# A change to a kernel

A Trainium2 kernel in Tile. Each change is traced through the code before it is run; then its result is given, and at the end why.

## The inputs

From the reference program:

~~~python
D_MODEL = 1024
BATCH = 1
SEQ = 512
DEPTH = 1
HEAD_DIM = 64
N_HEADS = D_MODEL // HEAD_DIM
ML_HEADS = N_HEADS // 4
FOX_HEADS = (N_HEADS - ML_HEADS) // 2
MOBA_HEADS = N_HEADS - ML_HEADS - FOX_HEADS
FOX_W = FOX_HEADS * HEAD_DIM
ML_W = ML_HEADS * HEAD_DIM
MOBA_W = MOBA_HEADS * HEAD_DIM
Q_BLOCK = 128
ML_CHUNK = 64
ML_CONV = 4
MOBA_BLOCK = 256
MOBA_TOPK = 3
ALIBI_MAX = 8.0
D_FF = ((8 * D_MODEL // 3 + 255) // 256) * 256
EPS = 1e-6
SPLIT_SIZES = (FOX_W, FOX_W, FOX_W, FOX_HEADS,
               ML_W, ML_W, ML_W, ML_HEADS, ML_HEADS, ML_W,
               MOBA_W, MOBA_W, MOBA_W)
IN_COLS = sum(SPLIT_SIZES)
kernel_name = 'hybrid_fox_mlstm_moba_block'
_drawn_inputs = setup_inputs
def setup_inputs(seed: int = 0) -> dict:
    key = jax.random.key(seed)
    ks = jax.random.split(key, 22)
    n = jax.random.normal
    f32 = jnp.float32
    return {
        'x': n(ks[0], (BATCH, SEQ, D_MODEL), f32),
        'c': n(ks[1], (BATCH, D_MODEL), f32),
        'w_ada': n(ks[2], (DEPTH, D_MODEL, 6 * D_MODEL), f32) * (0.5 * D_MODEL ** -0.5),
        'b_ada': n(ks[3], (DEPTH, 6 * D_MODEL), f32) * 0.01,
        'norm1_g': 1.0 + 0.02 * n(ks[4], (DEPTH, D_MODEL), f32),
        'norm2_g': 1.0 + 0.02 * n(ks[5], (DEPTH, D_MODEL), f32),
        'w_in': n(ks[6], (DEPTH, D_MODEL, IN_COLS), f32) * D_MODEL ** -0.5,
        'fox_f_bias': 2.0 + 0.1 * n(ks[7], (DEPTH, FOX_HEADS), f32),
        'fox_q_g': 1.0 + 0.02 * n(ks[8], (DEPTH, HEAD_DIM), f32),
        'fox_k_g': 1.0 + 0.02 * n(ks[9], (DEPTH, HEAD_DIM), f32),
        'ml_conv_w': n(ks[10], (DEPTH, ML_CONV, 2 * ML_W), f32) * ML_CONV ** -0.5,
        'ml_conv_b': 0.01 * n(ks[11], (DEPTH, 2 * ML_W), f32),
        'ml_i_bias': 0.1 * n(ks[12], (DEPTH, ML_HEADS), f32),
        'ml_f_bias': 3.0 + 0.1 * n(ks[13], (DEPTH, ML_HEADS), f32),
        'ml_h_g': 1.0 + 0.02 * n(ks[14], (DEPTH, ML_W), f32),
        'moba_q_g': 1.0 + 0.02 * n(ks[15], (DEPTH, HEAD_DIM), f32),
        'moba_k_g': 1.0 + 0.02 * n(ks[16], (DEPTH, HEAD_DIM), f32),
        'w_out': n(ks[17], (DEPTH, D_MODEL, D_MODEL), f32) * D_MODEL ** -0.5,
        'w_gate_up': n(ks[18], (DEPTH, D_MODEL, 2 * D_FF), f32) * D_MODEL ** -0.5,
        'w_down': n(ks[19], (DEPTH, D_FF, D_MODEL), f32) * D_FF ** -0.5,
    }
def setup_inputs(seed=0):
    import zlib
    import numpy as np
    out = dict(_drawn_inputs(seed))
    spreads = {}
    factors = {'b_ada': 5.728,
     'norm1_g': 8.0,
     'norm2_g': 8.0,
     'fox_f_bias': 8.0,
     'fox_q_g': 8.0,
     'fox_k_g': 8.0,
     'ml_conv_b': 64.0,
     'ml_i_bias': 64.0,
     'ml_f_bias': 8.0,
     'ml_h_g': 51.671,
     'moba_q_g': 8.0,
     'moba_k_g': 8.0}
    for name, (base, spread) in spreads.items():
        noise = np.random.default_rng([zlib.crc32(name.encode()), seed]).standard_normal(out[name].shape)
        drawn = base * np.exp(spread * noise) if base else spread * noise
        out[name] = __import__('jax').numpy.asarray(drawn.astype(out[name].dtype))
    for name, factor in factors.items():
        out[name] = (out[name] * factor).astype(out[name].dtype)
    return out
~~~

## The kernel

This version passes the check below.

~~~python
from contextlib import ExitStack
import concourse.bass as bass
import concourse.tile as tile
from concourse import mybir
from concourse.masks import make_identity
from concourse._compat import with_exitstack
F32 = mybir.dt.float32
F32R = mybir.dt.float32r
I32 = mybir.dt.int32
AF = mybir.ActivationFunctionType
ALU = mybir.AluOpType
AX = mybir.AxisListType
PSUM = bass.MemoryType.PSUM
P = 128
SEQ = 512
NT = SEQ // P
D = 1024
NK = D // P
DFF = 2816
NJ = DFF // P
EPS = 1e-6
NPRM = 88
NS = 4
WB = 6
WS = 4
SHK = 6
PRE = 4
FIRST = 12.5
RATE = 1.1
POST = 58
PREP = 4
LAG = 2
ADA0 = 6
OKT = (0, 1, 2, 5, 3, 4)
PTB = 2
SB = 4
BIG = 1e30
SQD = 1
WLG = 2
HFD = ()
ORD = "LWXCST"
OW = 0
OX = 0
OC = 2
OT = 3
FQ, FK, FV, FF = 0, 384, 768, 1152
MQK, MV, MO = 1158, 1670, 1934
BQ, BK, BV = 2190, 2574, 2958
@with_exitstack
def hybrid_block_kernel(
    ctx: ExitStack,
    tc: tile.TileContext,
    x, c, w_ada, b_ada, w_in, ml_h_g, w_out, w_gate_up, w_down, prm, gate_b, alibi, out,
    dbg=None,
):
    nc = tc.nc
    V, S, G, TE, SY = nc.vector, nc.scalar, nc.gpsimd, nc.tensor, nc.sync
    dbg = dbg or {}
    def dump(key, src):
        if key in dbg:
            SY.dma_start(dbg[key], src)
    cp = ctx.enter_context(tc.tile_pool(name="cp", bufs=1))
    ps = ctx.enter_context(tc.tile_pool(name="ps", bufs=1, space=PSUM))
    PSB = {"g": 4, "s": 2, "t": 2}
    def bank(tag, name):
        return ps.tile([P, 512], F32, tag=tag, name=name, bufs=PSB[tag])
    def f32(ap):
        return ap.bitcast(F32)
    ident = cp.tile([P, P], F32, name="ident")
    make_identity(nc, ident)
    ones = cp.tile([P, P], F32, name="ones")
    G.memset(ones, 1.0)
    tri = cp.tile([P, P], F32, name="tri")
    G.memset(tri, 1.0)
    G.affine_select(out=tri, in_=tri, pattern=[[1, P]], compare_op=ALU.is_ge,
                    fill=0.0, base=0, channel_multiplier=-1)
    mask = cp.tile([P, 512], F32, name="mask")
    G.memset(mask, 0.0)
    G.affine_select(out=mask[:, 384:512], in_=mask[:, 384:512], pattern=[[-1, P]],
                    compare_op=ALU.is_ge, fill=BIG, base=0, channel_multiplier=1)
    maskT = cp.tile([P, P], F32, name="maskT")
    G.memset(maskT, 0.0)
    G.affine_select(out=maskT, in_=maskT, pattern=[[1, P]], compare_op=ALU.is_ge,
                    fill=BIG, base=0, channel_multiplier=-1)
    cT = cp.tile([P, 8], F32, name="cT")
    SY.dma_start(cT, c[0].rearrange("(p k) -> p k", k=8))
    prmT = cp.tile([P, NPRM], F32, name="prmT")
    SY.dma_start(prmT, prm)
    gbias = cp.tile([P, 14], F32, name="gbias")
    SY.dma_start(gbias, gate_b.partition_broadcast(P))
    cs = cp.tile([P, 8], F32, name="cs")
    S.activation(cs, cT, AF.Silu)
    b1sc = cp.tile([P, 2, 8], F32, name="b1sc")
    V.tensor_scalar(b1sc[:, 0, :], prmT[:, 8:16], 1.0, None, op0=ALU.add)
    V.tensor_scalar(b1sc[:, 1, :], prmT[:, 32:40], 1.0, None, op0=ALU.add)
    gq8 = cp.tile([P, 2], F32, name="gq8")
    V.tensor_scalar(gq8[:, 0:1], prmT[:, 84:85], -0.125, None, op0=ALU.mult)
    V.tensor_scalar(gq8[:, 1:2], prmT[:, 86:87], -0.125, None, op0=ALU.mult)
    w_ada_v = w_ada[0].rearrange("(p k) n -> p k n", k=8)
    tiny = ctx.enter_context(tc.tile_pool(name="tiny", bufs=2))
    def rsqrt_(y, v, tag):
        shp = list(v.shape)
        sh = tiny.tile(shp, I32, tag=tag + "s", name=tag + "s")
        a = tiny.tile(shp, F32, tag=tag + "a", name=tag + "a")
        b = tiny.tile(shp, F32, tag=tag + "b", name=tag + "b")
        V.tensor_scalar(sh, v.bitcast(I32), 1, None, op0=ALU.logical_shift_right)
        V.tensor_scalar(y.bitcast(I32), sh, -1.0, float(0x5F3759DF), op0=ALU.mult, op1=ALU.add)
        for _ in range(3):
            V.scalar_tensor_tensor(a, y, -0.5, v, op0=ALU.mult, op1=ALU.mult)
            V.tensor_tensor(b, a, y, op=ALU.mult)
            V.scalar_tensor_tensor(y, b, 1.5, y, op0=ALU.add, op1=ALU.mult)
    def mm3(o, ah, al, wh, wl, start, stop):
        TE.matmul(o, ah, wh, start=start, stop=False)
        TE.matmul(o, ah, wl, start=False, stop=False)
        TE.matmul(o, al, wh, start=False, stop=stop)
    g1b = cp.tile([P, D], F32, name="g1b")
    mod2 = cp.tile([P, 2, 8], F32, name="mod2")
    actp = ctx.enter_context(tc.tile_pool(name="actp", bufs=1))
    st = ExitStack()
    def act_tile(name, dt=F32R):
        return actp.tile([P, 512], dt, tag="act", name=name, bufs=26)
    def act_pair(name):
        return act_tile(name + "h"), act_tile(name + "l")
    hnT = [act_pair(f"hn{k}") for k in range(NK)]
    yT = [None] * NK
    qkz = [act_tile(f"qkz{m}", F32) for m in range(4)]
    adp = ctx.enter_context(tc.tile_pool(name="adp", bufs=2))
    wp = ctx.enter_context(tc.tile_pool(name="wp", bufs=WB))
    def wload(src, n, name, lo=None):
        s_ = wp.tile([P, 512], F32, tag="ws", name=name + "s", bufs=WS)
        for a, o in (src if isinstance(src, list) else [(src, 0)]):
            if len(a.shape) == 3:
                w_ = a.shape[1] * a.shape[2]
                SY.dma_start(s_[:, o:o + w_].rearrange("p (a b) -> p a b", a=a.shape[1]), a)
            else:
                SY.dma_start(s_[:, o:o + a.shape[-1]], a)
        h_ = wp.tile([P, 512], F32R, tag="wh", name=name + "h")
        S.activation(h_[:, :n], s_[:, :n], AF.Copy)
        l_ = wp.tile([P, 512], F32R, tag="wl", name=name + "l")
        (lo or V).tensor_tensor(l_[:, :n], s_[:, :n], f32(h_[:, :n]), op=ALU.subtract)
        return h_, l_
    with ExitStack() as s0:
        xp = s0.enter_context(tc.tile_pool(name="xp", bufs=1))
        ap_ = s0.enter_context(tc.tile_pool(name="ap", bufs=2))
        xt = []
        ss = cp.tile([P, NT], F32, name="ss")
        v1 = cp.tile([P, NT], F32, name="v1")
        rs = cp.tile([P, NT], F32, name="rs")
        for t in range(NT):
            xx = xp.tile([P, D], F32, name=f"x{t}")
            SY.dma_start(xx, x[0, t * P:(t + 1) * P, :])
            xt.append(xx)
        for th in (slice(0, 2), slice(2, 4)):
            t0, t1 = th.start, th.start + 1
            sq = [ap_.tile([P, D], F32, tag=f"sq{i}", name=f"sq{t0 + i}", bufs=1) for i in range(2)]
            S.activation(sq[0], xt[t0], AF.Square, accum_out=ss[:, t0:t0 + 1])
            if SQD:
                V.tensor_tensor_reduce(out=sq[1], in0=xt[t1], in1=xt[t1], op0=ALU.mult, op1=ALU.add,
                                       scale=1.0, scalar=0.0, accum_out=ss[:, t1:t1 + 1])
            else:
                S.activation(sq[1], xt[t1], AF.Square, accum_out=ss[:, t1:t1 + 1])
            V.tensor_scalar(v1[:, th], ss[:, th], 1.0 / D, EPS, op0=ALU.mult, op1=ALU.add)
            rsqrt_(rs[:, th], v1[:, th], "n4")
            V.tensor_scalar(xt[t0], xt[t0], rs[:, t0:t1], None, op0=ALU.mult)
            S.activation(xt[t1], xt[t1], AF.Copy, scale=rs[:, t1:t1 + 1])
        gT = [bank("g", f"gT{m}") for m in range(4)]
        box = {}
        def st_load(kc):
            asc = ap_.tile([P, 8, P], F32, tag="asc", name=f"asc{kc}", bufs=4)
            SY.dma_start(asc, w_ada_v[:, :, D + kc * P:D + kc * P + P])
            ash = ap_.tile([P, 8, P], F32, tag="ash", name=f"ash{kc}", bufs=4)
            SY.dma_start(ash, w_ada_v[:, :, kc * P:kc * P + P])
            box["a", kc] = asc, ash
        def st_sum(kc):
            asc, ash = box["a", kc]
            a1 = ap_.tile([P, P], F32, tag="a1", name=f"a1{kc}")
            a2 = ap_.tile([P, P], F32, tag="a2", name=f"a2{kc}")
            V.tensor_scalar(a1, asc[:, 0, :], cs[:, 0:1], None, op0=ALU.mult)
            S.activation(a2, ash[:, 0, :], AF.Copy, scale=cs[:, 0:1])
            for k in range(1, 8):
                V.scalar_tensor_tensor(a1, asc[:, k, :], cs[:, k:k + 1], a1, op0=ALU.mult, op1=ALU.add)
                if k < SHK:
                    S.activation(ash[:, k, :], ash[:, k, :], AF.Copy, scale=cs[:, k:k + 1])
                    G.tensor_tensor(a2, a2, ash[:, k, :], op=ALU.add)
            box["s", kc] = a1, a2
        def st_w(kc):
            box["w", kc] = wload(w_in[0, kc * P:(kc + 1) * P, MQK:MQK + 512], 512, f"w0{kc}",
                                 G if kc % 4 < WLG else V)
        def st_px(kc):
            px = bank("s", f"px{kc}")
            for t in range(NT):
                TE.transpose(px[:, t * P:(t + 1) * P], xt[t][:, kc * P:(kc + 1) * P], ident)
            box["px", kc] = px
        def st_mod(kc):
            asc, ash = box["a", kc]
            a1, a2 = box["s", kc]
            pc = bank("t", f"pc{kc}")
            for k in range(SHK, 8):
                TE.matmul(pc[:, 1:2], ash[:, k, :], cs[:, k:k + 1], start=k == SHK, stop=False)
            TE.matmul(pc[:, 1:2], a2, ones[:, 0:1], start=SHK == 8, stop=True)
            TE.matmul(pc[:, 0:1], a1, ones[:, 0:1], start=True, stop=True)
            m1 = ap_.tile([P, 2], F32, tag="m1", name=f"m1{kc}")
            V.scalar_tensor_tensor(m1[:, 0:1], pc[:, 0:1], b1sc[:, 0, kc:kc + 1],
                                   prmT[:, 48 + kc:49 + kc], op0=ALU.add, op1=ALU.mult)
            V.tensor_tensor(m1[:, 1:2], pc[:, 1:2], prmT[:, kc:kc + 1], op=ALU.add)
            px = box["px", kc]
            hf = ap_.tile([P, 512], F32, tag="hf", name=f"hf{kc}", bufs=2)
            if kc % 8 in HFD:
                V.tensor_scalar(hf, px, m1[:, 0:1], m1[:, 1:2], op0=ALU.mult, op1=ALU.add)
            else:
                S.activation(hf, px, AF.Identity, scale=m1[:, 0:1], bias=m1[:, 1:2])
            hh, hl = hnT[kc]
            S.activation(hh, hf, AF.Copy)
            V.tensor_tensor(hl, hf, f32(hh), op=ALU.subtract)
        def st_T(kc):
            hh, hl = hnT[kc]
            wh, wl = box["w", kc]
            for part in ((wh, hh), (wl, hh), (wh, hl)):
                for m in range(4):
                    ms = slice(m * P, (m + 1) * P)
                    TE.matmul(gT[m], part[0][:, ms], part[1], start=kc == 0 and part[0] is wh and part[1] is hh,
                              stop=kc == NK - 1 and part[1] is hl)
        stages = {"L": (st_load, 0), "S": (st_sum, 0), "W": (st_w, OW), "X": (st_px, OX),
                  "C": (st_mod, OC), "T": (st_T, OT)}
        for i in range(NK + 4):
            for ch in ORD:
                f, off = stages[ch]
                if 0 <= i - off < NK:
                    f(i - off)
        for m in range(4):
            w3 = prmT[:, 76 + m:77 + m]
            cb = prmT[:, 80 + m:81 + m]
            gs_ = ap_.tile([P, 512], F32, tag="gs", name=f"gs{m}", bufs=4)
            if m % 2:
                V.tensor_copy(gs_, gT[m])
            else:
                S.activation(gs_, gT[m], AF.Copy)
            cy = ap_.tile([P, 512], F32, tag="cy", name=f"cy{m}", bufs=4)
            S.activation(cy, gs_, AF.Identity, scale=w3, bias=cb)
            for d in (1, 2, 3):
                wt = prmT[:, 64 + 4 * (3 - d) + m:65 + 4 * (3 - d) + m]
                V.scalar_tensor_tensor(cy[:, d:512], gs_[:, 0:512 - d], wt, cy[:, d:512],
                                       op0=ALU.mult, op1=ALU.add)
            S.activation(qkz[m], cy, AF.Silu)
    for m in range(4):
        dump(f"qkz{m}", qkz[m])
    hp = st.enter_context(tc.tile_pool(name="hp", bufs=1, reuse_waits="tile"))
    steps = []
    def add_group(name, kts, srcf, n, lhs, after):
        box = {}
        def load(kt):
            box["w", kt] = wload(srcf(kt), n, f"{name}w{kt}", G if kt % 2 else V)
        def half(kt, hb):
            if kt == kts[0]:
                for t in (2 * hb, 2 * hb + 1):
                    box[t] = bank("g", f"{name}{t}")
            wh, wl = box["w", kt]
            ah, al = lhs(kt)
            for t in (2 * hb, 2 * hb + 1):
                tsl = slice(t * P, (t + 1) * P)
                mm3(box[t][:, :n], ah[:, tsl], al[:, tsl], wh[:, :n], wl[:, :n],
                    kt == kts[0], kt == kts[-1])
            if kt == kts[-1] and hb == 1:
                after([box[t] for t in range(NT)])
        for kt in kts:
            steps.append((lambda kt=kt: load(kt), lambda hb, kt=kt: half(kt, hb)))
    KTS = list(range(NK))
    def hn(kt):
        return hnT[kt]
    Vm = [hp.tile([P, NT, 2, 130], F32R, tag="V", name=f"Vm{i}", bufs=4) for i in range(2)]
    for i in range(2):
        G.memset(f32(Vm[i][:, :, :, 128:130]), 1.0)
    gt = hp.tile([P, NT, 14], F32, name="gt")
    ng = [P, NT, 10]
    Fc = hp.tile(ng, F32, name="Fc")
    ar = hp.tile(ng, F32, name="ar")
    em = hp.tile([P, NT, 4], F32, name="em")
    RW = hp.tile([P, 512], F32R, name="RW")
    G.memset(f32(RW[0:64, :]), 0.0)
    sel = hp.tile([64, 4, P], F32R, name="sel")
    AL = hp.tile([64, 512], F32R, name="AL")
    def row_constants():
        self_ = hp.tile([P, 512], F32, tag="P1", name="self_", bufs=SB)[0:64, :]
        sv = self_.rearrange("p (h e) -> p h e", h=4)
        G.memset(self_, 1.0)
        for r0 in (0, 32):
            for sg_ in (1, -1):
                G.affine_select(out=sv[r0:r0 + 32], in_=sv[r0:r0 + 32], pattern=[[sg_, 4], [0, P]],
                                compare_op=ALU.is_ge, fill=0.0, base=0, channel_multiplier=-sg_)
        V.tensor_copy(sel, sv)
        al = hp.tile([P, 512], F32, tag="P1", name="al", bufs=SB)
        SY.dma_start(al[0:6, :], alibi)
        S.activation(AL[0:6, :], al[0:6, :], AF.Copy)
        V.tensor_tensor(AL[32:38, :], al[0:6, :], f32(AL[0:6, :]), op=ALU.subtract)
    def after_a(pA):
        for t in range(NT):
            V.tensor_tensor(gt[:, t, :], pA[t][:, 256:270], gbias, op=ALU.add)
        for t in range(NT):
            for i in range(2):
                src = pA[t][:, i * P:(i + 1) * P].rearrange("p (h e) -> p h e", h=2)
                S.activation(Vm[i][:, t, :, 0:64], src, AF.Copy)
                V.tensor_tensor(Vm[i][:, t, :, 64:128], src, f32(Vm[i][:, t, :, 0:64]), op=ALU.subtract)
    def gates_1():
        fx = gt[:, :, 4:14]
        lf, u_, z_, z2, pl = (hp.tile(ng, F32, name=n) for n in ("lf", "u_", "z_", "z2", "pl"))
        V.scalar_tensor_tensor(u_, fx, -1.0, fx, op0=ALU.mult, op1=ALU.max)
        S.activation(u_, u_, AF.Exp, scale=-1.0)
        V.tensor_scalar(z_, u_, 2.0, None, op0=ALU.add)
        V.reciprocal(z_, z_)
        V.tensor_tensor(z_, z_, u_, op=ALU.mult)
        V.tensor_tensor(z2, z_, z_, op=ALU.mult)
        V.tensor_scalar(pl, z2, 1.0 / 17.0, None, op0=ALU.mult)
        for kk in range(7, 0, -1):
            V.scalar_tensor_tensor(pl, pl, 1.0 / (2 * kk + 1), z2, op0=ALU.add, op1=ALU.mult)
        V.scalar_tensor_tensor(pl, pl, 1.0, z_, op0=ALU.add, op1=ALU.mult)
        V.tensor_scalar(lf, fx, 0.0, None, op0=ALU.min)
        V.scalar_tensor_tensor(lf, pl, -2.0, lf, op0=ALU.mult, op1=ALU.add)
        pre = hp.tile([P, 2, 10], F32, name="pre")
        V.tensor_tensor(pre[:, 0, :], lf[:, 0, :], lf[:, 1, :], op=ALU.add)
        V.tensor_tensor(pre[:, 1, :], pre[:, 0, :], lf[:, 2, :], op=ALU.add)
        return lf, pre
    def gates_2(lf, pre):
        pF = bank("t", "pF")
        for t in range(NT):
            o = pF[:, t * 10:(t + 1) * 10]
            TE.matmul(o, tri, lf[:, t, :], start=True, stop=t == 0)
            if t:
                TE.matmul(o, ones, lf[:, 0, :] if t == 1 else pre[:, t - 2, :], start=False, stop=True)
        V.tensor_copy(Fc, pF[:, 0:40].rearrange("p (t g) -> p t g", t=NT))
        V.tensor_tensor(ar[:, :, 0:4], gt[:, :, 0:4], Fc[:, :, 0:4], op=ALU.subtract)
        V.tensor_copy(ar[:, :, 4:10], Fc[:, :, 4:10])
    def gates_3():
        pR = bank("t", "pR")
        for t in range(NT):
            TE.transpose(pR[0:10, t * P:(t + 1) * P], ar[:, t, :], ident)
        rr = hp.tile([P, 512], F32, tag="P1", name="rr", bufs=SB)
        V.tensor_copy(rr[0:10, :], pR[0:10, :])
        Mr = hp.tile([P, 512], F32, tag="P1", name="Mr", bufs=SB)[0:4, :]
        V.tensor_tensor_scan(Mr, rr[0:4, :], rr[0:4, :], 0.0, op0=ALU.max, op1=ALU.max)
        S.activation(RW[0:4, :], Mr, AF.Copy)
        V.tensor_tensor(RW[32:36, :], Mr, f32(RW[0:4, :]), op=ALU.subtract)
        S.activation(RW[64:74, :], rr[0:10, :], AF.Copy)
        rh = hp.tile([P, 512], F32, tag="P1", name="rh", bufs=SB)
        V.tensor_copy(rh[0:10, :], f32(RW[64:74, :]))
        V.tensor_tensor(RW[96:106, :], rr[0:10, :], rh[0:10, :], op=ALU.subtract)
        return Mr
    def gates_4(Mr):
        pM = bank("t", "pM")
        for t in range(NT):
            TE.transpose(pM[:, t * 4:(t + 1) * 4], Mr[:, t * P:(t + 1) * P], ident[0:4, 0:4])
        V.tensor_tensor(em, Fc[:, :, 0:4], pM[:, 0:16].rearrange("p (t g) -> p t g", t=NT), op=ALU.add)
        S.activation(em, em, AF.Exp, scale=-1.0)
    def ada_half(c0, name, bias):
        acc = adp.tile([P, 512], F32, tag="aacc", name=name, bufs=1)
        for k in range(8):
            s_ = adp.tile([P, 512], F32, tag="ast", name=f"{name}s{k}", bufs=2)
            SY.dma_start(s_, w_ada_v[:, k, c0:c0 + 512])
            if k == 0:
                V.tensor_scalar(acc, s_, cs[:, 0:1], None, op0=ALU.mult)
            else:
                V.scalar_tensor_tensor(acc, s_, cs[:, k:k + 1], acc, op0=ALU.mult, op1=ALU.add)
            yield
        if bias:
            s_ = adp.tile([P, 512], F32, tag="ast", name=f"{name}b", bufs=2)
            SY.dma_start(s_[0:1, :], b_ada[:, c0:c0 + 512])
            V.tensor_tensor(acc[0:1, :], acc[0:1, :], s_[0:1, :], op=ALU.add)
        yield
        return acc
    def ada_row(c0, dst, name):
        for hf_ in range(2):
            acc = yield from ada_half(c0 + 512 * hf_, f"{name}{hf_}", True)
            pb = bank("t", f"{name}p{hf_}")
            TE.matmul(pb, ones, acc, start=True, stop=True)
            S.activation(dst[:, 512 * hf_:512 * hf_ + 512], pb, AF.Copy)
    def ada_col(c0, name, idx):
        m = mod2[:, idx, :]
        for hf_ in range(2):
            acc = yield from ada_half(c0 + 512 * hf_, f"{name}{hf_}", False)
            pb = bank("t", f"{name}p{hf_}")
            for k in range(4):
                TE.matmul(pb[:, k:k + 1], acc[:, k * P:(k + 1) * P], ones[:, 0:1], start=True, stop=True)
            h4 = slice(4 * hf_, 4 * hf_ + 4)
            b_ = b1sc[:, 1, h4] if idx == 0 else prmT[:, 24 + 4 * hf_:28 + 4 * hf_]
            V.tensor_tensor(m[:, h4], pb[:, 0:4], b_, op=ALU.add)
        if idx == 0:
            V.tensor_tensor(m, m, prmT[:, 56:64], op=ALU.mult)
    def ada_all():
        yield from ada_row(2 * D, g1b, "g1")
        yield from ada_col(4 * D, "sc2", 0)
        yield from ada_col(3 * D, "sh2", 1)
    ada = ada_all()
    MIX = [hp.tile([P, 512], F32R, name=f"MIX{i}") for i in range(NS)]
    K1 = [hp.tile([P, 512], F32R, name=f"K1{i}") for i in range(NS)]
    Q2 = [hp.tile([P, 512], F32R, name=f"Q2{i}") for i in range(NS)]
    K2 = [hp.tile([P, 512], F32R, name=f"K2{i}") for i in range(NS)]
    for i in range(NS):
        G.memset(f32(Q2[i][64:66, :]), 1.0)
    slot_no = [0]
    def pairt(name):
        return hp.tile([P, 512], F32R, tag="pair", name=name, bufs=4)
    def cpd(dst, src):
        SY.dma_start(f32(dst), f32(src))
    def stack(qh, ql, kh, kl, bias=None):
        ops = []
        for j in range(2):
            js = slice(64 * j, 64 * j + 64)
            i_ = slot_no[0] = (slot_no[0] + 1) % NS
            mix, k1, q2, k2 = MIX[i_], K1[i_], Q2[i_], K2[i_]
            cpd(mix[0:64, :], qh[js, :])
            cpd(mix[64:128, :], ql[js, :])
            cpd(k1[0:64, :], kh[js, :])
            cpd(k1[64:128, :], kh[js, :])
            cpd(q2[0:64, :], qh[js, :])
            cpd(k2[0:64, :], kl[js, :])
            if bias is not None:
                bt, b0 = bias(j)
                cpd(k2[64:65, :], bt[b0:b0 + 1, :])
                cpd(k2[65:66, :], bt[b0 + 32:b0 + 33, :])
            ops.append((mix, k1, q2, k2))
        return ops
    def split_chunk(ci, src, eng):
        yT[ci] = act_pair(f"y{ci}")
        yh, yl = yT[ci]
        S.activation(yh, src, AF.Copy)
        eng.tensor_tensor(yl, src, f32(yh), op=ALU.subtract)
    gmo = hp.tile([P, NT, 256], F32, name="gmo")
    def after_e(pE):
        hgb = hp.tile([P, 256], F32, tag="rsq", name="hgb", bufs=2)
        SY.dma_start(hgb, ml_h_g.partition_broadcast(P))
        for t in range(NT):
            S.activation(gmo[:, t, :], pE[t][:, 0:256], AF.Tanh, scale=0.5)
            G.tensor_scalar(gmo[:, t, :], gmo[:, t, :], 0.5, 0.5, op0=ALU.mult, op1=ALU.add)
            G.tensor_tensor(gmo[:, t, :], gmo[:, t, :], hgb, op=ALU.mult)
    NSLOT = 80
    at = {i: [] for i in range(-10, NSLOT)}
    def plan_mlstm(pr, s0):
        b = {}
        def prep():
            zq, zk = qkz[pr], qkz[2 + pr]
            qh, ql, kh, kl = (pairt(f"m{n}{pr}") for n in ("qh", "ql", "kh", "kl"))
            S.activation(qh, zq, AF.Copy)
            G.tensor_tensor(ql, zq, f32(qh), op=ALU.subtract)
            S.activation(kh, zk, AF.Copy, scale=0.125)
            V.scalar_tensor_tensor(kl, zk, 0.125, f32(kh), op0=ALU.mult, op1=ALU.subtract)
            b["ops"] = stack(qh, ql, kh, kl)
            b["num"] = hp.tile([P, NT, 2, 64], F32, tag="num", name=f"num{pr}", bufs=2)
            b["den"] = tiny.tile([P, NT, 2], F32, tag="den", name=f"den{pr}", bufs=2)
        def front(j, kt):
            h = 2 * pr + j
            mix, k1, q2, k2 = b["ops"][j]
            if kt == 0:
                b["mb"] = mb = bank("t", f"mb{h}")
                TE.matmul(mb, sel[:, h, :], RW[0:64, :], start=True, stop=True)
                b["smh", j] = hp.tile([P, 1664], F32R, tag="PTh", name=f"smh{h}", bufs=PTB)
                b["sml", j] = hp.tile([P, 1664], F32R, tag="PTl", name=f"sml{h}", bufs=PTB)
            mb, smh, sml = b["mb"], b["smh", j], b["sml", j]
            n = 512 - P * kt
            q0 = kt * P
            sb = bank("s", f"ms{h}{kt}")
            TE.matmul(sb[:, :n], k1[:, q0:q0 + P], mix[:, q0:], start=True, stop=False)
            TE.matmul(sb[:, :n], k2[0:64, q0:q0 + P], q2[0:64, q0:], start=False, stop=True)
            ac = ar[:, kt, h:h + 1]
            E = hp.tile([P, 512], F32, tag="P1", name=f"E{h}{kt}", bufs=SB)
            V.scalar_tensor_tensor(E[:, 0:P], mb[:, q0:q0 + P], ac, maskT,
                                   op0=ALU.subtract, op1=ALU.max)
            S.activation(E[:, 0:P], E[:, 0:P], AF.Exp, scale=-1.0)
            if n > P:
                S.activation(E[:, P:n], mb[:, q0 + P:], AF.Exp, scale=-1.0, bias=ac)
            sm = hp.tile([P, 512], F32, tag="P1", name=f"sm{h}{kt}", bufs=SB)
            V.tensor_tensor(sm[:, :n], sb[:, :n], E[:, :n], op=ALU.mult)
            dst = slice(512 * kt, 512 * kt + n)
            S.activation(smh[:, dst], sm[:, :n], AF.Copy)
            G.tensor_tensor(sml[:, dst], sm[:, :n], f32(smh[:, dst]), op=ALU.subtract)
        def pv(j, q2_):
            h = 2 * pr + j
            smh, sml, num, den = b["smh", j], b["sml", j], b["num"], b["den"]
            ob = bank("t", f"mo{h}{q2_}")
            for qq in range(2):
                qt = 2 * q2_ + qq
                oo = ob[:, 130 * qq:130 * qq + 130]
                for part in (smh, sml):
                    for kt in range(qt + 1):
                        blk = slice(384 * kt + P * qt, 384 * kt + P * qt + P)
                        TE.matmul(oo, part[:, blk], Vm[pr][:, kt, j, :],
                                  start=kt == 0 and part is smh, stop=kt == qt and part is sml)
            ov = ob[:, 0:260].rearrange("p (a e) -> p a e", a=2)
            ts_ = slice(2 * q2_, 2 * q2_ + 2)
            nl = hp.tile([P, 2, 64], F32, tag="nl", name=f"nl{h}{q2_}", bufs=2)
            S.activation(nl, ov[:, :, 64:128], AF.Copy)
            V.tensor_tensor(num[:, ts_, j, :], ov[:, :, 0:64], nl, op=ALU.add)
            V.tensor_copy(den[:, ts_, j], ov[:, :, 128])
        def post_1():
            num, den = b["num"], b["den"]
            bc = [P, NT, 2, 64]
            ab = tiny.tile([P, NT, 2], F32, tag="ab", name=f"ab{pr}")
            V.scalar_tensor_tensor(ab, den, -1.0, den, op0=ALU.mult, op1=ALU.max)
            V.tensor_tensor(ab, ab, em[:, :, 2 * pr:2 * pr + 2], op=ALU.max)
            V.reciprocal(ab, ab)
            V.tensor_tensor(num, num, ab.unsqueeze(3).to_broadcast(bc), op=ALU.mult)
            hsq = hp.tile(bc, F32, tag="yp", name=f"hsq{pr}", bufs=2)
            S.activation(hsq, num, AF.Square)
            hv = tiny.tile([P, NT, 2], F32, tag="hv", name=f"hv{pr}")
            hr = tiny.tile([P, NT, 2], F32, tag="hr", name=f"hr{pr}")
            V.tensor_reduce(hv, hsq, axis=AX.X, op=ALU.add)
            V.tensor_scalar(hv, hv, 1.0 / 64, EPS, op0=ALU.mult, op1=ALU.add)
            rsqrt_(hr, hv, "n8")
            V.tensor_tensor(num, num, hr.unsqueeze(3).to_broadcast(bc), op=ALU.mult)
            ym = num.rearrange("p t h e -> p t (h e)")
            V.tensor_tensor(ym, ym, gmo[:, :, pr * P:(pr + 1) * P], op=ALU.mult)
            b["ym"] = ym
        def post_2():
            pt = bank("t", f"myt{pr}")
            for t in range(NT):
                TE.transpose(pt[:, t * P:(t + 1) * P], b["ym"][:, t, :], ident)
            split_chunk(3 + pr, pt, V)
        at[s0 - 3].append(prep)
        for j in range(2):
            for kt in range(NT):
                at[s0 + 4 * j + kt].append(lambda j=j, kt=kt: front(j, kt))
            at[s0 + 4 * j + 3].append(lambda j=j: pv(j, 0))
            at[s0 + 4 * j + 5].append(lambda j=j: pv(j, 1))
        at[POST + pr].append(post_1)
        at[POST + pr + 3].append(post_2)
    proj = {}
    def add_qkv(nm, c0, pr):
        def after(gg):
            raw = hp.tile([P, NT, 4, 64], F32, tag="raw", name=f"{nm}raw{pr}", bufs=2)
            vt = hp.tile([P, NT * 256], F32R, tag="V", name=f"{nm}v{pr}", bufs=4,
                         padded_shape=[P, NT * 260]).rearrange("p (t b e) -> p t b e", t=NT, b=4)
            ssq = tiny.tile([P, NT, 4], F32, tag="ssq", name=f"{nm}ssq{pr}")
            rst = tiny.tile([P, NT, 4], F32, tag="rst", name=f"{nm}rst{pr}")
            for t in range(NT):
                src = gg[t][:, 0:256].rearrange("p (h e) -> p h e", h=4)
                S.activation(raw[:, t], src, AF.Copy)
                vs = gg[t][:, 256:384].rearrange("p (b e) -> p b e", b=2)
                S.activation(vt[:, t, 0:4:3, :], vs, AF.Copy)
                V.tensor_tensor(vt[:, t, 1:3, :], vs, f32(vt[:, t, 0:4:3, :]), op=ALU.subtract)
                sq = hp.tile([P, 4, 64], F32, tag="rsq", name=f"{nm}sq{pr}{t}", bufs=2)
                S.activation(sq, raw[:, t], AF.Square)
                V.tensor_reduce(ssq[:, t, :], sq, axis=AX.X, op=ALU.add)
            V.tensor_scalar(ssq, ssq, 1.0 / 64, EPS, op0=ALU.mult, op1=ALU.add)
            rsqrt_(rst, ssq, "n16")
            G.tensor_tensor(raw, raw, rst.unsqueeze(3).to_broadcast([P, NT, 4, 64]), op=ALU.mult)
            proj[nm, pr] = raw, vt
        add_group(f"{nm}{pr}", KTS, lambda kt: w_in[0, kt * P:(kt + 1) * P, c0:c0 + 1152].rearrange(
            "p (s n) -> p s n", s=3)[:, :, pr * P:(pr + 1) * P], 384, hn, after)
    def blkview(tl, qt):
        full = tl[:, P * qt:P * qt + 1]
        ap = [list(full.ap[0]), [384, qt + 1], [1, P]]
        return bass.AP(tensor=full.tensor, offset=full.offset, ap=ap)
    def plan_softmax(nm, pr, s0, gq, gk, brow, ci):
        b = {}
        def prep(i):
            raw, vt = proj[nm, pr]
            gcol, lab = ((gq, "q"), (gk, "k"))[i]
            pt = bank("t", f"{nm}{lab}t{pr}")
            for t in range(NT):
                TE.transpose(pt[:, t * P:(t + 1) * P],
                             raw[:, t, 2 * i:2 * i + 2, :].rearrange("p a e -> p (a e)"), ident)
            hi, lo = pairt(f"{nm}{lab}h{pr}"), pairt(f"{nm}{lab}l{pr}")
            S.activation(hi, pt, AF.Copy, scale=gcol)
            V.scalar_tensor_tensor(lo, pt, gcol, f32(hi), op0=ALU.mult, op1=ALU.subtract)
            b[lab] = hi, lo
            if i == 1:
                b["ops"] = stack(*b["q"], *b["k"], bias=lambda j: brow(2 * pr + j))
                b["yp"] = hp.tile([P, 512], F32, tag="yp", name=f"{nm}yp{pr}", bufs=2)
        def front(j, qt):
            h = 2 * pr + j
            mix, k1, q2, k2 = b["ops"][j]
            n = (qt + 1) * P
            qs = slice(qt * P, (qt + 1) * P)
            sb = bank("s", f"{nm}s{h}{qt}")
            TE.matmul(sb[:, :n], mix[:, qs], k1[:, :n], start=True, stop=False)
            TE.matmul(sb[:, :n], q2[0:66, qs], k2[0:66, :n], start=False, stop=True)
            mn = tiny.tile([P, 1], F32, tag="mn", name=f"{nm}mn{h}{qt}", bufs=4)
            V.tensor_tensor_reduce(out=sb[:, :n], in0=sb[:, :n], in1=mask[:, 512 - n:512],
                                   op0=ALU.add, op1=ALU.min, scale=1.0, scalar=3e38, accum_out=mn)
            p1 = hp.tile([P, 512], F32, tag="P1", name=f"{nm}p1{h}{qt}", bufs=SB)
            ls = tiny.tile([P, 1], F32, tag="ls", name=f"{nm}ls{h}{qt}", bufs=4)
            S.activation(p1[:, :n], sb[:, :n], AF.Exp, scale=-1.0, bias=mn, accum_out=ls)
            V.reciprocal(ls, ls)
            G.tensor_scalar(p1[:, :n], p1[:, :n], ls, 1.0, op0=ALU.mult, op1=ALU.mult)
            b["p", j, qt] = p1
        def back(j, qt):
            h = 2 * pr + j
            if qt == 0:
                b["pth", j] = hp.tile([P, 1664], F32R, tag="PTh", name=f"{nm}pth{h}", bufs=PTB)
                b["ptl", j] = hp.tile([P, 1664], F32R, tag="PTl", name=f"{nm}ptl{h}", bufs=PTB)
            p1 = b["p", j, qt]
            pt = bank("t", f"{nm}pt{h}{qt}")
            for kt in range(qt + 1):
                TE.transpose(pt[:, kt * P:(kt + 1) * P], p1[:, kt * P:(kt + 1) * P], ident)
            src = pt[:, :(qt + 1) * P].rearrange("p (k e) -> p k e", e=P)
            dh, dl = blkview(b["pth", j], qt), blkview(b["ptl", j], qt)
            S.activation(dh, src, AF.Copy)
            V.tensor_tensor(dl, src, f32(dh), op=ALU.subtract)
        def pv(j):
            h = 2 * pr + j
            js = slice(64 * j, 64 * j + 64)
            yp, vt = b["yp"], proj[nm, pr][1]
            pth, ptl = b["pth", j], b["ptl", j]
            ob = bank("t", f"{nm}o{h}")
            for part in (pth, ptl):
                for kt in range(NT):
                    lv = vt[:, kt, 2 * j:2 * j + 2, :].rearrange("p a e -> p (a e)")
                    TE.matmul(ob[:, kt * P:], lv, part[:, 512 * kt:384 * kt + 512],
                              start=kt == 0 and part is pth, stop=kt == NT - 1 and part is ptl)
            os_ = slice(64 - 64 * j, 128 - 64 * j)
            S.activation(yp[js, :], ob[os_, :], AF.Copy)
            V.tensor_tensor(yp[js, :], ob[js, :], yp[js, :], op=ALU.add)
            if j == 1:
                dump(f"y{ci}", yp)
                split_chunk(ci, yp, G if ci < 7 else V)
        at[s0 - PREP].append(lambda: prep(0))
        at[s0 - PREP + 1].append(lambda: prep(1))
        for j in range(2):
            for qt in range(NT):
                at[s0 + 4 * j + qt].append(lambda j=j, qt=qt: front(j, qt))
                at[s0 + 4 * j + qt + LAG].append(lambda j=j, qt=qt: back(j, qt))
            at[s0 + 4 * j + 3 + LAG + 1].append(lambda j=j: pv(j))
    x1 = []
    def add_x1(t, hf_, pb, eng):
        hs = slice(512 * hf_, 512 * hf_ + 512)
        tm = hp.tile([P, 512], F32, tag="P1", name=f"ot{t}{hf_}", bufs=SB)
        V.tensor_tensor(tm, pb, g1b[:, hs], op=ALU.mult)
        eng.tensor_tensor(x1[t][hf_], x1[t][hf_], tm, op=ALU.add)
    def wo(kc, hf_):
        return w_out[0, kc * P:(kc + 1) * P, 512 * hf_:512 * hf_ + 512]
    def load_x1():
        x1.extend([[act_tile(f"x1{t}{b}", F32) for b in range(2)] for t in range(NT)])
        for b in range(2):
            for t in range(NT):
                SY.dma_start(x1[t][b], x[0, t * P:(t + 1) * P, 512 * b:512 * b + 512])
    def after_o(hf_):
        def f(gg):
            for t in range(NT):
                add_x1(t, hf_, gg[t], G)
        return f
    add_group("A", KTS, lambda kt: [(w_in[0, kt * P:(kt + 1) * P, MV:MV + 264], 0),
                                    (w_in[0, kt * P:(kt + 1) * P, FF:FF + 6], 264)], 270, hn, after_a)
    add_qkv("F", FQ, 0)
    add_qkv("F", FQ, 1)
    add_qkv("F", FQ, 2)
    for pr in range(3):
        add_qkv("B", BQ, pr)
    add_group("E", KTS, lambda kt: w_in[0, kt * P:(kt + 1) * P, MO:MO + 256], 256, hn, after_e)
    for hf_ in range(2):
        add_group(f"o{hf_}", OKT, lambda kt, hf_=hf_: wo(kt, hf_), 512, lambda kt: yT[kt], after_o(hf_))
    gs = {}
    row_constants()
    def g12():
        gs["lf"] = gates_1()
    def g3():
        gates_2(*gs["lf"])
    def g4():
        gs["M"] = gates_3()
    plan_mlstm(0, 0)
    plan_mlstm(1, 8)
    for i in range(3):
        plan_softmax("F", i, 16 + 8 * i, gq8[:, 0:1], prmT[:, 85:86], lambda h: (RW, 68 + h), i)
    for i in range(3):
        plan_softmax("B", i, 40 + 8 * i, gq8[:, 1:2], prmT[:, 87:88], lambda h: (AL, h), 5 + i)
    queue = []
    for i in sorted(at):
        queue += [(i + k / len(at[i]), f) for k, f in enumerate(at[i])]
    extra = {8: [g12], 9: [g3], 10: [g4], 11: [lambda: gates_4(gs["M"])],
             len(steps) - 2 * len(OKT) + 2: [load_x1]}
    def attend(now):
        while queue and (now is None or queue[0][0] <= (now - FIRST) * RATE):
            queue.pop(0)[1]()
    for j in range(PRE):
        steps[j][0]()
    for j, (load, half) in enumerate(steps):
        if j + PRE < len(steps):
            steps[j + PRE][0]()
        attend(j)
        half(0)
        attend(j + 0.5)
        for f in extra.get(j, []):
            f()
        half(1)
        if j >= ADA0:
            next(ada, None)
    for _ in ada:
        pass
    late = {}
    for kc in (6, 7):
        for hf_ in range(2):
            late[kc, hf_] = wload(wo(kc, hf_), 512, f"ol{kc}{hf_}", G if hf_ else V)
    lk = sorted({kc for kc, _ in late})
    attend(None)
    for t in range(NT):
        tsl = slice(t * P, (t + 1) * P)
        pbs = [bank("g", f"ol{t}{hf_}") for hf_ in range(2)]
        for kc in lk:
            for hf_ in range(2):
                wh, wl = late[kc, hf_]
                yh, yl = yT[kc]
                mm3(pbs[hf_], yh[:, tsl], yl[:, tsl], wh, wl, kc == lk[0], kc == lk[-1])
        for hf_ in range(2):
            add_x1(t, hf_, pbs[hf_], V)
    for t in range(NT):
        for b in range(2):
            dump(f"x1{t}{b}", x1[t][b])
    st.close()
    fp = ctx.enter_context(tc.tile_pool(name="fp", bufs=1, reuse_waits="tile"))
    ss2 = fp.tile([P, NT, 2], F32, name="ss2")
    v2 = fp.tile([P, NT], F32, name="v2")
    r2 = fp.tile([P, NT], F32, name="r2")
    g2b = fp.tile([P, D], F32, name="g2b")
    h2 = [act_pair(f"h2{k}") for k in range(NK)]
    for hb in range(2):
        tt = (2 * hb, 2 * hb + 1)
        th = slice(2 * hb, 2 * hb + 2)
        xn = [fp.tile([P, D], F32, tag=f"xn{i}", name=f"xn{t}") for i, t in enumerate(tt)]
        for i, t in enumerate(tt):
            for b in range(2):
                S.activation(xn[i][:, 512 * b:512 * b + 512], x1[t][b], AF.Square,
                             accum_out=ss2[:, t, b:b + 1])
        V.tensor_tensor(v2[:, th], ss2[:, th, 0], ss2[:, th, 1], op=ALU.add)
        V.tensor_scalar(v2[:, th], v2[:, th], 1.0 / D, EPS, op0=ALU.mult, op1=ALU.add)
        rsqrt_(r2[:, th], v2[:, th], "n2")
        for i, t in enumerate(tt):
            for b in range(2):
                V.tensor_scalar(xn[i][:, 512 * b:512 * b + 512], x1[t][b], r2[:, t:t + 1], None,
                                op0=ALU.mult)
        tsl = slice(256 * hb, 256 * hb + 256)
        for kp in range(NK // 2):
            px = bank("s", f"p2{hb}{kp}")
            hf = fp.tile([P, 512], F32, tag="hf2", name=f"hf2{hb}{kp}", bufs=2)
            for kk in range(2):
                kc = 2 * kp + kk
                for i in range(2):
                    TE.transpose(px[:, (2 * kk + i) * P:(2 * kk + i + 1) * P],
                                 xn[i][:, kc * P:(kc + 1) * P], ident)
                o = slice(256 * kk, 256 * kk + 256)
                sc_, sh_ = mod2[:, 0, kc:kc + 1], mod2[:, 1, kc:kc + 1]
                if kk:
                    V.tensor_scalar(hf[:, o], px[:, o], sc_, sh_, op0=ALU.mult, op1=ALU.add)
                else:
                    S.activation(hf[:, o], px[:, o], AF.Identity, scale=sc_, bias=sh_)
                S.activation(h2[kc][0][:, tsl], hf[:, o], AF.Copy)
                V.tensor_tensor(h2[kc][1][:, tsl], hf[:, o], f32(h2[kc][0][:, tsl]), op=ALU.subtract)
    gu_v = w_gate_up[0].rearrange("p (b n) -> p b n", b=2)
    aT = [(fp.tile([P, 512], F32R, name=f"ah{j}"), fp.tile([P, 512], F32R, name=f"al{j}"))
          for j in range(NJ)]
    ada2 = ada_row(5 * D, g2b, "g2")
    def glu(j, gate, up):
        sg = fp.tile([P, 512], F32, tag="sg", name=f"sg{j}", bufs=2)
        if isinstance(gate, tuple):
            for g_, u_, o in zip(gate, up, (slice(0, 256), slice(256, 512))):
                S.activation(sg[:, o], g_[:, 0:256], AF.Silu)
                V.tensor_tensor(sg[:, o], u_[:, 0:256], sg[:, o], op=ALU.mult)
        else:
            S.activation(sg, gate, AF.Silu)
            V.tensor_tensor(sg, up, sg, op=ALU.mult)
        S.activation(aT[j][0], sg, AF.Copy)
        G.tensor_tensor(aT[j][1], sg, f32(aT[j][0]), op=ALU.subtract)
    def wgu(kc, j0, n):
        return gu_v[kc * P:(kc + 1) * P, :, j0 * P:j0 * P + n]
    for j, tags in ((0, "gggg"), (1, "sstt")):
        ws = [wload([(wgu(2 * k, j, P), 0), (wgu(2 * k + 1, j, P), 256)], 512, f"fw{j}{k}")
              for k in range(NK // 2)]
        bb = [bank(tg, f"f{j}{i}") for i, tg in enumerate(tags)]
        for hb in range(2):
            hs = slice(256 * hb, 256 * hb + 256)
            for kc in range(NK):
                wh, wl = ws[kc // 2]
                hh, hl = h2[kc]
                for i in range(2):
                    o = bb[2 * hb + i][:, 0:256]
                    cs_ = slice(256 * (kc % 2) + i * P, 256 * (kc % 2) + (i + 1) * P)
                    TE.matmul(o, wh[:, cs_], hh[:, hs], start=kc == 0, stop=False)
                    TE.matmul(o, wh[:, cs_], hl[:, hs], start=False, stop=False)
                    TE.matmul(o, wl[:, cs_], hh[:, hs], start=False, stop=kc == NK - 1)
        glu(j, (bb[0], bb[2]), (bb[1], bb[3]))
    for jp in range(1, NJ // 2):
        tags = ("s", "s", "t", "t") if jp % 2 == 0 else ("g", "g", "g", "g")
        bb = [bank(tg, f"f{jp}{i}") for i, tg in enumerate(tags)]
        for kc in range(NK):
            wh, wl = wload(wgu(kc, 2 * jp, 256), 512, f"fw{jp}{kc}")
            hh, hl = h2[kc]
            for i in range(4):
                cs_ = slice(i * P, (i + 1) * P)
                TE.matmul(bb[i], wh[:, cs_], hh, start=kc == 0, stop=False)
                TE.matmul(bb[i], wh[:, cs_], hl, start=False, stop=False)
                TE.matmul(bb[i], wl[:, cs_], hh, start=False, stop=kc == NK - 1)
        for i in range(2):
            glu(2 * jp + i, bb[i], bb[2 + i])
        for _ in range(3):
            next(ada2, None)
    for hf_ in range(2):
        hs = slice(512 * hf_, 512 * hf_ + 512)
        tags = ("s", "s", "t", "t") if hf_ == 1 else ("g", "g", "g", "g")
        gg = [bank(tg, f"d{hf_}{t}") for t, tg in enumerate(tags)]
        for j in range(NJ):
            wh, wl = wload(w_down[0, j * P:(j + 1) * P, hs], 512, f"dw{hf_}{j}")
            for t in range(NT):
                tsl = slice(t * P, (t + 1) * P)
                mm3(gg[t], aT[j][0][:, tsl], aT[j][1][:, tsl], wh, wl, j == 0, j == NJ - 1)
        for t in range(NT):
            ot = fp.tile([P, 512], F32, tag="sg", name=f"fo{hf_}{t}", bufs=2)
            V.tensor_tensor(ot, gg[t], g2b[:, hs], op=ALU.mult)
            V.tensor_tensor(ot, ot, x1[t][hf_], op=ALU.add)
            SY.dma_start(out[0, t * P:(t + 1) * P, hs], ot)
_SMALL = ["norm1_g", "norm2_g", "ml_conv_w", "ml_conv_b"]
def _layout(inputs):
    import numpy as np
    got = {n: np.ascontiguousarray(inputs[n]) for n in
           ("x", "c", "w_ada", "b_ada", "w_in", "ml_h_g", "w_out", "w_gate_up", "w_down")}
    rows = [inputs["b_ada"]] + [inputs[n] for n in _SMALL]
    for n in ("fox_q_g", "fox_k_g", "moba_q_g", "moba_k_g"):
        rows += [inputs[n], inputs[n]]
    flat = np.concatenate([np.asarray(r).reshape(-1) for r in rows])
    got["prm"] = np.ascontiguousarray(flat.reshape(NPRM, P).T)
    got["gate_b"] = np.concatenate([np.asarray(inputs[n]).reshape(1, -1)
                                    for n in ("ml_i_bias", "ml_f_bias", "fox_f_bias")], axis=1)
    slopes = np.exp2(-8.0 * np.arange(1, 7, dtype=np.float32) / 6).astype(np.float32)
    got["alibi"] = np.ascontiguousarray(-slopes[:, None] * np.arange(SEQ, dtype=np.float32)[None, :])
    return got
def kernel(**inputs):
    import concourse.bacc as _bacc
    import concourse.tile as _tile
    from concourse import mybir as _mybir
    from concourse.bass_utils import run_bass_kernel_spmd as _run
    nc = _bacc.Bacc("TRN2", target_bir_lowering=False, num_devices=1,
                    dynamic_dma_scratch_size=1024)
    arrays, args = {}, []
    for name, a in _layout(inputs).items():
        arrays[f"in_{name}_dram"] = a
        args.append(nc.dram_tensor(f"in_{name}_dram", a.shape, _mybir.dt.from_np(a.dtype), kind="ExternalInput").ap())
    args.append(nc.dram_tensor("out_0_dram", (1, SEQ, D), _mybir.dt.float32, kind="ExternalOutput").ap())
    with _tile.TileContext(nc) as tc:
        hybrid_block_kernel(tc, *args)
    r = _run(nc, [arrays], core_ids=[0])
    return r.results[0]["out_0_dram"]
~~~

## The check

Each version is built for the chip and then run in the instruction-level simulator with its race detector on. The run must end, and the outputs must be finite and agree with the reference within bounds. A version can fail by a data race, a semaphore race, a deadlock, NaN or inf, wrong values, a read of memory that it has not written, or a refusal by the build. The simulator fills memory that was never written with NaN and refuses most reads of bytes that still belong to an earlier tile. Tile gives a tile its slot at its first write; tiles of one tag take their slots in the order in which the code first writes them, while other ready work may be reordered; a deadlock over slots is found when the kernel is built.

## Change 1, to the kernel above

~~~diff
--- before.py
+++ after.py
@@ -35,6 +35,7 @@
 PTB = 2
 SB = 4
 BIG = 1e30
+ORDER1 = 1
 SQD = 1
 WLG = 2
 HFD = ()
@@ -46,6 +47,25 @@
 FQ, FK, FV, FF = 0, 384, 768, 1152
 MQK, MV, MO = 1158, 1670, 1934
 BQ, BK, BV = 2190, 2574, 2958
+class _InOrder:
+    def __init__(self, tc, eng, on):
+        self._tc, self._eng, self._on, self._last = tc, eng, on, None
+    def __getattr__(self, name):
+        f = getattr(self._eng, name)
+        def call(*a, **k):
+            r = f(*a, **k)
+            ins = getattr(r, "ins", None)
+            if ins is None or not self._on[0]:
+                self._last = None
+            else:
+                if self._last is not None:
+                    self._tc.add_manual_dep(
+                        ins, self._last.name,
+                        mybir.DependencyInfo(mybir.DependencyClass.NoSync, mybir.DependencyReason.DATA),
+                        reason="issue order")
+                self._last = ins
+            return r
+        return call
 @with_exitstack
 def hybrid_block_kernel(
     ctx: ExitStack,
@@ -56,6 +76,8 @@
     nc = tc.nc
     V, S, G, TE, SY = nc.vector, nc.scalar, nc.gpsimd, nc.tensor, nc.sync
     dbg = dbg or {}
+    in_order = [ORDER1]
+    V, S, G, TE = (_InOrder(tc, e, in_order) for e in (V, S, G, TE))
     def dump(key, src):
         if key in dbg:
             SY.dma_start(dbg[key], src)
@@ -244,6 +266,7 @@
             S.activation(qkz[m], cy, AF.Silu)
     for m in range(4):
         dump(f"qkz{m}", qkz[m])
+    in_order[0] = 0
     hp = st.enter_context(tc.tile_pool(name="hp", bufs=1, reuse_waits="tile"))
     steps = []
     def add_group(name, kts, srcf, n, lhs, after):
~~~

### Trace

**Step 1. The diff, hunk by hunk.**
- Hunk 1: a constant, `ORDER1 = 1`. No buffer.
- Hunk 2: class `_InOrder`, a proxy over one engine. Each call that returns something with `.ins` gets a NoSync edge against the previous call's instruction on that proxy, through `add_manual_dep`.
- Hunk 3: `in_order = [ORDER1]`, and V, S, G, TE are rebound to proxies. SY is left bare.
- Hunk 4: `in_order[0] = 0` just before pool `hp` opens. Everything from `make_identity` to the four `S.activation(qkz[m], cy, AF.Silu)` is therefore under the flag. No shape, index, bank count or tag changes anywhere.

**Step 2. Does the Python work?**
`__getattr__` fires only for names not set on the instance; `_tc`, `_eng`, `_on`, `_last` are set in `__init__`. `(lo or V)` in `wload` tests truth of a proxy: Python looks for `__bool__` and `__len__` on the type, not through the instance's `__getattr__`, so the proxy is true. `make_identity(nc, ident)` goes through `nc` and receives no edge; its data dependencies remain. No new operand reaches the hardware, so legality is unchanged.

**Step 3. Which way does the edge point?**
The call is `add_manual_dep(ins, self._last.name, ...)`, the newer instruction first and the older second. The interface's related form, `issue_after`, adds an edge "to" the earlier instruction "from" each later one. So the newer instruction depends on the older one, and each of the four engines is held to the order of the text. The class being NoSync means no semaphore, but the scheduler still has to keep the order. The `.ins` attribute is not defined in the printed lines; the proxy is written on the ground that instruction calls return it.

**Step 4. What can an order in the text break?**
Adding order between instructions removes no data dependency, so no new race or stale read follows from it. What it can break is slot supply: a tile whose first write is written before the last read of the tile whose slot it needs. Free reordering lets that write be delayed behind later work of its engine; a pinned queue does not. So each rotating tag in the first phase needs its distances counted.

The pipeline is `for i in range(NK + 4)` over `ORD = "LWXCST"` with offsets L 0, W `OW` = 0, X `OX` = 0, C `OC` = 2, S 0, T `OT` = 3. One trip is L(i), W(i), X(i), C(i-2), S(i), T(i-3).

**Step 5. `asc` and `ash`, 4 slots.**
Writers are SY DMAs, which are not pinned. `asc` kc is last read in S(kc), trip kc. `ash` kc is last read in C(kc), trip kc+2, by `TE.matmul(pc[:, 1:2], ash[:, k, :], ...)` for k = 6, 7. The slot is wanted again in trip kc+4. Two trips to spare.

**Step 6. `a1` and `a2`, 2 slots.**
They are written in S(kc) and last read in C(kc), trip kc+2. The third pair, S(2), comes in trip 2, and C(0) comes in trip 2 as well. In `"LWXCST"` C stands before S, so the matmuls reading a1(0) and a2(0) are written before V and S write a1(2), a2(2). Exactly enough.

**Step 7. `ws`, `wh`, `wl`, `m1`, `hf`.**
`ws` has 4 slots and is read within the same `wload`. `wh`/`wl` have `WB` = 6; W(kc) is last read by T(kc) in trip kc+3, and W(kc+6) is later. `m1` and `hf` are made and consumed inside one C. All close.

**Step 8. `px`, tag "s": how many slots against how many live tiles?**
`PSB = {"g": 4, "s": 2, "t": 2}`, so `bank("s", f"px{kc}")` rotates over 2 banks. Its first write is `TE.transpose(px[:, t * P:(t + 1) * P], xt[t][...], ident)` in X(kc), trip kc. Its last read is in C(kc), trip kc+2: with `HFD = ()` it is `S.activation(hf, px, AF.Identity, scale=m1[:, 0:1], bias=m1[:, 1:2])`.

By hand, TE calls in text order:
- trip 0: X(0), four transposes, px0 takes one bank. C(-2) is skipped.
- trip 1: X(1), four transposes, px1 takes the other bank.
- trip 2: X(2), four transposes into px2; then C(0), the pc0 matmuls.

In trip 2 X stands before C. px2 needs px0's bank, and px0 has not yet been read. Here the distance is short by one, unlike a1 in step 6.

**Step 9. Does anything outside TE release px0?**
The release of px0 needs the `hf0` activation. That takes `m1[:, 0:1]` and `m1[:, 1:2]`. These are written by V from `pc[:, 0:1]` and `pc[:, 1:2]`. `pc` of kc 0 is written by TE only: two matmuls on `ash[:, 6..7, :]`, one on `a2`, one on `a1`. No other path produces m1.

In the unpinned text this is harmless: the pc0 matmuls have a free "t" bank and ready operands, so they can go ahead of X(2)'s first transpose, and px0 is then freed.

Under the change, the TE proxy's `_last` at the first pc0 matmul is the fourth transpose of X(2), since C(0) directly follows X(2) in trip 2. The edge makes pc0 wait for X(2). The ring is: X(2)'s first transpose waits for a bank; the bank waits for hf0; hf0 waits for m1; m1 waits for pc0's matmuls; those wait for X(2)'s transposes. It closes with no outside exit.

**Step 10. Could px2 take another bank?**
Tags "g" and "t" are separate tags with their own slots, and 4 + 2 + 2 fills the 8 banks the Trainium skill gives for PSUM. Nor can px2 go first into an unused "s" slot: px0 and px1 are written in order and hold both, and px1 is read only in C(1), trip 3, behind the same transposes. Middle and last trips (X(5) before C(3), X(7) before C(5)) repeat the pattern but are never reached.

**Step 11. The remaining places.**
`sq0`/`sq1` with one slot are rewritten after their only writer. `rsqrt_` temporaries are consumed in line. `gT` takes 4 "g" banks at T(0), none taken before. `pc` on "t" is consumed inside C. `gs` and `cy` have 4 slots for m = 0..3. None adds a fault. The later pipeline, with the flag at 0, resets `_last` to None and stays free.

**Step 12. Weighing.**
One fault was found, and it holds on every schedule: two "s" banks, three px tiles wanted before the first is read, with TE pinned to the text. It should surface when slots are assigned during the build, before any simulated instruction. The only doubt is whether calls return `.ins` and whether the NoSync edge binds the scheduler; the stated use of such an edge is to enforce an ordering. The forecast is a deadlock.

Verdict before the run: it deadlocks (chance of passing: 4 in 100).

### Result

The version deadlocked.

~~~text
DeadlockException: Deadlock detected!
Tile px2_274 (needed by I-275, InstMatmult from kernel.py::56) is waiting for a slot of tag 's' of pool 'ps' (bufs=2); all of that tag's slots are held by px0_202, px1_238.
Tile ash4_374 (needed by I-375, InstDMACopy from kernel.py::194) is waiting for a slot of tag 'ash' of pool 'ap' (bufs=4); all of that tag's slots are held by ash0_194, ash1_230, ash2_266, ash3_314.
Tile asc6_492 (needed by I-493, InstDMACopy from kernel.py::192) is waiting for a slot of tag 'asc' of pool 'ap' (bufs=4); all of that tag's slots are held by asc2_264, asc3_312, asc4_372, asc5_432.
Tile w07s_556 (needed by I-557, InstDMACopy from kernel.py::158) is waiting for a slot of tag 'ws' of pool 'wp' (bufs=4); all of that tag's slots are held by w03s_316, w04s_376, w05s_436, w06s_496.
Tile g11_1303 (needed by I-1306, InstTensorScalarPtr from kernel.py::56) is waiting for a slot of tag 'aacc' of pool 'adp' (bufs=1); all of that tag's slots are held by g10_915.
Tile g11s2_1406 (needed by I-1407, InstDMACopy from kernel.py::380) is waiting for a slot of tag 'ast' of pool 'adp' (bufs=2); all of that tag's slots are held by g11s0_1304, g11s1_1355.
If the tiles on a line above must be live at the same time, raise bufs= for their tag or give some of them another tag.
  line 856, in kernel: with _tile.TileContext(nc) as tc:
~~~

## Trying a fix

Steps 8 and 9 found it: `px2_274` waits for tag 's' (bufs=2), held by `px0_202` and `px1_238`. A repair must write C(i-2) before X(i). PSUM has no ninth bank, so `ORD` is the place; pinning stays whole.

~~~diff
--- before.py
+++ after.py
@@ -40,5 +40,5 @@
 WLG = 2
 HFD = ()
-ORD = "LWXCST"
+ORD = "LWCXST"
 OW = 0
 OX = 0
~~~

C(0) now precedes X(2), so hf0 frees px0's bank before px2's first transpose. At most two px tiles are live. C(i-2) still finds px made two trips earlier, and still precedes S(i), so a1 and a2 keep two slots. The ash, ws, wh, pc and gT distances stay closed. The other waits in the message look like consequences. The remaining risk is a hidden fault where the unpinned phase meets the pinned one; it seems small. Chance of passing: 91 in 100.

The patched version passed the check.

The run confirms the reorder: with C(i-2) written before X(i), the build orders every instruction and the outputs pass; the patched version was not run on a chip. The patch cures the fault and keeps all pinning. It gives up X(i) being written ahead of C(i-2). The try's "must" and "so `ORD` is the place" are too strong: `OX = 1` also writes X(2) after C(0), and a copy of px in SBUF could free the bank earlier.

## Why change 1 failed

The deciding rule is that, on a pinned engine, the write that wants a slot must not stand before an instruction of that engine on which the freeing of the slot depends. It follows from the given slot rule, slots in order of first write, and the edges in `_InOrder`. The kernel that passed had the same `ORD`, `OX` and `OC`, but TE was not pinned, so the pc0 matmuls could overtake X(2).

On a chip. The build stops while the instructions are being ordered, so no program exists and nothing reaches a chip.

The trace in hindsight. The trace's forecast was right. Step 8 decided it, by writing out TE's calls for trips 0 to 2; step 9 closed the ring by finding that TE alone produces pc0. Both hold on recount. Step 5 is incomplete, since `S.activation(ash[:, k, :], ash[:, k, :]` also writes ash. The doubts of steps 3 and 12, whether `.ins` exists and whether a NoSync edge binds the scheduler, rested on unseen builder code; the deadlock on px2 settles both for TE, the engine on which the ring turns. The pass of the patched version bears out the count.

To carry over. When an engine is pinned to program order, write out its calls for the first trips of a software pipeline and check, for each rotating tag, that neither the last read of the tile in the slot nor anything that read depends on, the pinned order included, has to wait for the first write that needs the slot again.
